# A change to a kernel

A Trainium2 kernel in Tile. Each change is traced through the code before it is run; then its result is given, and at the end why.

## The inputs

From the reference program:

~~~python
D_MODEL = 2048
BATCH = 1
SEQ = 256
DEPTH = 1
CHUNK = 64
Q_BLOCK = 128
PLE_DIM = 256
NORM_EPS = 1e-6
RW_HEADS = 16
RW_HEAD_DIM = 64
RW_WIDTH = RW_HEADS * RW_HEAD_DIM
RW_DECAY_LORA = 64
RW_A_LORA = 64
RW_GATE_LORA = 160
RW_GN_EPS = 64e-5
RW_COLS = 3 * RW_WIDTH + RW_DECAY_LORA + RW_A_LORA + RW_GATE_LORA
RW_SPLITS = (RW_WIDTH, 2 * RW_WIDTH, 3 * RW_WIDTH, 3 * RW_WIDTH + RW_DECAY_LORA, 3 * RW_WIDTH + RW_DECAY_LORA + RW_A_LORA)
MLA_HEADS = 8
MLA_Q_RANK = 512
MLA_KV_RANK = 512
MLA_NOPE = 128
MLA_ROPE = 64
MLA_V = 128
MLA_COLS = MLA_Q_RANK + MLA_KV_RANK + MLA_ROPE
ROPE_BASE = 10000.0
GATE_COLS = 2 * D_MODEL
IN_COLS = RW_COLS + MLA_COLS + GATE_COLS
D_FF = 5632
CONV_W = 3
kernel_name = 'hybrid_rwkv7_mla_convffn_block'
~~~

The reference program's inputs, by name, type and shape:

~~~text
x: float32 [1, 256, 2048]
p: float32 [1, 1, 256, 256]
positions: int32 [1, 256]
pre_mix_norm: float32 [1, 2048]
w_in: float32 [1, 2048, 8544]
rw_mu: float32 [1, 3360]
rw_w0: float32 [1, 1024]
rw_w2: float32 [1, 64, 1024]
rw_a0: float32 [1, 1024]
rw_a2: float32 [1, 64, 1024]
rw_g2: float32 [1, 160, 1024]
rw_k_k: float32 [1, 1024]
rw_k_a: float32 [1, 1024]
rw_r_k: float32 [1, 16, 64]
rw_lnx_w: float32 [1, 1024]
rw_lnx_b: float32 [1, 1024]
mla_q_norm: float32 [1, 512]
mla_w_q_up: float32 [1, 512, 1536]
mla_kv_norm: float32 [1, 512]
mla_w_kv_up: float32 [1, 512, 2048]
w_branch_rw: float32 [1, 1024, 2048]
w_branch_mla: float32 [1, 1024, 2048]
w_out: float32 [1, 2048, 2048]
post_mix_norm: float32 [1, 2048]
pre_ffn_norm: float32 [1, 2048]
w_up: float32 [1, 2048, 11264]
conv_w: float32 [1, 3, 11264]
conv_b: float32 [1, 11264]
w_down: float32 [1, 5632, 2048]
post_ffn_norm: float32 [1, 2048]
w_ple: float32 [1, 256, 2048]
w_ple_gate: float32 [1, 2048, 2048]
ple_norm: float32 [1, 2048]
~~~

## The kernel

This version passes the check below. Parts that the changes do not touch are left out, as marked.

~~~python
from contextlib import ExitStack, nullcontext
import numpy as np
import concourse.bass as bass
import concourse.tile as tile
from concourse import mybir
F32 = mybir.dt.float32
F32R = mybir.dt.float32r
I32 = mybir.dt.int32
AF = mybir.ActivationFunctionType
ALU = mybir.AluOpType
AX = mybir.AxisListType
PSUM = bass.MemoryType.PSUM
P = 128
T = 256
D = 2048
KB = D // P
C = 64
NCH = T // C
NPAIR = 8
NFF = 44
WC = 1024
NH = 8
DS = float(np.exp(-0.5))
STEP, SUB = 2.4, 1.56
NONE, READY, FREE, HOLD, AHEAD, TAIL = 0, 2, 3, 5, 6, 7
INV_FREQ = [1.0, 0.7498942017555237, 0.5623413324356079, 0.4216965138912201, 0.3162277638912201, 0.23713737726211548,
# ... lines 27 to 32 left out
_VEC = [("g_pre", 16), ("g_ffn", 16), ("mu", 27), ("w0", 8), ("a0", 8), ("k_k", 8), ("k_a", 8), ("r_k", 8),
# ... lines 34 to 38 left out
NV = _n
LEVELS = [16, 32]
_CST = [("ident", 128), ("bones", 128), ("gmask", 128), ("lm", 64 * 2), ("m16", 4), ("i16", 16),
        ("smask", 256), ("hsel", 2)]
_CSM = [("ones", 128), ("amask", 384), ("rot", 128), ("dup", 128), ("duprot", 128), ("swap", 128), ("tail", 128), ("freq", 1)]
# ... lines 44 to 51 left out
NM = _n
def _consts():
    c, mc = np.zeros((128, NC_), np.float32), np.zeros((128, NM), np.float32)
    def put(k, a):
        d, o = (c, CO) if k in CO else (mc, MO)
        d[:, o[k]:o[k] + a.shape[1]] = a
# ... lines 58 to 93 left out
    put("freq", np.tile(np.array(INV_FREQ, np.float32), 4)[:, None])
    return c, mc
_TWO_PI = 2.0 * np.pi
def _bits(v, n):
    m, e = np.frexp(v)
    return float(np.ldexp(np.floor(m * 2 ** n), e - n))
# ... lines 100 to 103 left out
MAGIC = 12582912.0
PIMAX = 3.1415925
def hybrid_block(tc, A):
    nc = tc.nc
    es = ExitStack()
    mm = nc.tensor.matmul
    act = nc.scalar.activation
    tt = nc.vector.tensor_tensor
    ts = nc.vector.tensor_scalar
    stt = nc.vector.scalar_tensor_tensor
    cp = es.enter_context(tc.tile_pool(name="cp", bufs=1))
    cst = cp.tile([P, NC_], F32, name="cst")
    vec = cp.tile([P, NV], F32, name="vec")
    def V(k, i=0, n=1):
        return vec[:, VO[k] + i:VO[k] + i + n]
    def K(k, i=0, n=128):
        return cst[:, CO[k] + i:CO[k] + i + n]
    st = cp.tile([P, 64], F32, name="st")
    sp = es.enter_context(tc.tile_pool(name="sp", bufs=4))
    wp = es.enter_context(tc.tile_pool(name="wp", bufs=2))
    nch = [0]
    def wchunk(ap, k, keep=None):
        nch[0] += 1
        h, l = [], []
        with tc.high_priority(None if nch[0] > 8 else 0):
            raw = wp.tile([P, WC], F32, name="raw", bufs=3)
            nc.sync.dma_start(raw[:], ap)
            for c in range(0, WC, 512):
                if keep is None:
                    hi = wp.tile([P, 512], F32R, name="hi", bufs=5)
                    lo = wp.tile([P, 512], F32R, name="lo", bufs=5)
                else:
                    hi, lo = keep(c // 512)
                nc.scalar.copy(hi[:], raw[:, c:c + 512])
                tt(out=lo[:], in0=raw[:, c:c + 512], in1=hi[:].bitcast(F32), op=ALU.subtract)
                h.append(hi)
                l.append(lo)
        def cols(s):
            def at(i, c, n):
                c += i * (WC // k)
                return s[c // 512][:, c % 512:c % 512 + n]
            return at
        return cols(h), cols(l)
    def split(hi, lo, src):
        act(hi, src, AF.Copy)
        tt(out=lo, in0=src, in1=hi.bitcast(F32), op=ALU.subtract)
    def fm(ps, hi, lo, cols, mov, first, last):
        n = len(mov)
        for c, col in enumerate(cols):
            o = ps[:, c, :].rearrange("p (a t) -> p a t", a=2)
            for i in range(n):
                f, l = first and i == 0, last and i == n - 1
                h, _, both = mov[i]
                if l:
                    mm(ps[:, c, T:2 * T], lo(i, col, P), h, start=False, stop=False)
                    mm(o, hi(i, col, P), both, start=f, stop=True)
                else:
                    mm(o, hi(i, col, P), both, start=f, stop=False)
                    mm(ps[:, c, T:2 * T], lo(i, col, P), h, start=False, stop=False)
    def fm3(ps, hi, lo, cols, mov, first, last):
        n, m = len(mov), len(cols)
        for i in range(n):
            for c, col in enumerate(cols):
                f, l = first and c == 0 and i == 0, last and c == m - 1 and i == n - 1
                mm(ps[:, c, :], hi(i, col, P), mov[i][:, 0:T], start=f, stop=False)
                mm(ps[:, c, :], hi(i, col, P), mov[i][:, T:2 * T], start=False, stop=False)
                mm(ps[:, c, :], lo(i, col, P), mov[i][:, 0:T], start=False, stop=l)
            yield 1
    def tm(ps, hi, lo, sta, first, last, tok=(0, 1)):
        n = len(sta)
        for i in range(n):
            f, l = first and i == 0, last and i == n - 1
            for t in tok:
                h, x = sta[i][:, t * P:t * P + P], sta[i][:, T + t * P:T + t * P + P]
                for g, b in enumerate(ps[t]):
                    mm(b[:], h, hi(i, g * 512, 512), start=f, stop=False)
                for g, b in enumerate(ps[t]):
                    mm(b[:], h, lo(i, g * 512, 512), start=False, stop=False)
                for g, b in enumerate(ps[t]):
                    mm(b[:], x, hi(i, g * 512, 512), start=False, stop=l)
    RA, RB = 1.681914091, 0.703952253
    def rsqrt(dst, v, w):
        t, p = w
        ts(out=dst.bitcast(I32), in0=v.bitcast(I32), scalar1=-0.5, scalar2=float(0x5F1FFFF9), op0=ALU.mult, op1=ALU.add)
        if dst.shape[1] == 1:
            ts(out=t, in0=dst, scalar1=dst, scalar2=v, op0=ALU.mult, op1=ALU.mult)
        else:
            tt(out=t, in0=dst, in1=dst, op=ALU.mult)
            tt(out=t, in0=t, in1=v, op=ALU.mult)
        stt(out=dst, in0=t, scalar=-RA / RB, in1=dst, op0=ALU.add, op1=ALU.mult)
        if dst.shape[1] == 1:
            ts(out=t, in0=dst, scalar1=dst, scalar2=v, op0=ALU.mult, op1=ALU.mult)
        else:
            tt(out=t, in0=dst, in1=dst, op=ALU.mult)
            tt(out=t, in0=t, in1=v, op=ALU.mult)
        ts(out=p, in0=t, scalar1=-0.375 * RB ** 5, scalar2=1.25 * RB ** 3, op0=ALU.mult, op1=ALU.add)
        tt(out=p, in0=p, in1=t, op=ALU.mult)
        stt(out=dst, in0=p, scalar=-1.875 * RB, in1=dst, op0=ALU.add, op1=ALU.mult)
    def rstd_col(dst, ss, n):
        v = sp.tile([P, 6], F32, name="rv")
        w = dst.shape[1]
        ts(out=v[:, 0:w], in0=ss, scalar1=1.0 / n, scalar2=1e-6, op0=ALU.mult, op1=ALU.add)
        rsqrt(dst, v[:, 0:w], (v[:, 2:2 + w], v[:, 4:4 + w]))
    def to_fm(ptile, dst, rows, gain, kbs):
        for k in range(kbs[0], kbs[1], 2):
            ps = ptile("tr")
            for kb in (k, k + 1):
                o = ps[:, (kb - k) * T:(kb - k) * T + T]
                for t in range(2):
                    nc.tensor.transpose(o[:, t * P:t * P + P], rows[:, t, kb * P:kb * P + P], ident)
                if gain is not None:
                    g = V(gain, kb)
                    a = act(dst[kb][0], o, AF.Copy, scale=g)
                    v = stt(out=dst[kb][1], in0=o, scalar=g, in1=dst[kb][0].bitcast(F32),
                            op0=ALU.mult, op1=ALU.subtract)
            if gain is None:
                o = ps[:].rearrange("p (k t) -> p k t", k=2)
                hi, lo = (two(dst[k][x], dst[k + 1][x]) for x in range(2))
                a = act(hi, o, AF.Copy)
                v = tt(out=lo, in0=o, in1=hi.bitcast(F32), op=ALU.subtract)
        return a, v
    ident = K("ident")
    esp = ExitStack()
    big = es.enter_context(tc.tile_pool(name="big", bufs=1))
    def act_tile(nm, o=lambda k: 0, apart=False):
        t = big.tile([P, KB * 2 * T + 128], F32R, name=nm, tag="act")
        if not apart:
            return [(t[:, x:x + T], t[:, x + T:x + 2 * T], t[:, x:x + 2 * T]) for x in (o(k) + 2 * T * k for k in range(KB))]
        return [(t[:, x:x + T], t[:, T * k:T * k + T],
                 bass.AP(t[:].tensor, t[:, T * k:T * k + T].offset, [t[:].ap[0], [x - T * k, 2], [1, T]]))
                for k, x in ((k, o(k) + KB * T + T * k) for k in range(KB))]
    def two(a, b):
        return bass.AP(a.tensor, a.offset, [a.ap[0], [b.offset - a.offset, 2], a.ap[1]])
    def row_tile(nm, s, shape=None, dt=F32):
        return big.tile(shape or [P, 2, D], dt, name=nm, tag=f"row{s}")
    def y_tile(nm):
        return row_tile(nm, 1, [P, 16 * T + 128], F32R)[:, 8:8 + 16 * T].rearrange("p (b t) -> p b t", b=8)
    uT = act_tile("uT", lambda k: 8)
    psd = esp.enter_context(tc.tile_pool(name="psd", bufs=4, space=PSUM))
    pss = esp.enter_context(tc.tile_pool(name="pss", bufs=2, space=PSUM))
    nsm = [0]
    def small(nm, par=None):
        if par is None:
            par = nsm[0] % 2
            nsm[0] += 1
        return pss.tile([P, 512], F32, name=nm, tag=f"s{par}")
    xT = row_tile("xT", 0, [P, KB, T])
    def x_load(eng, kb, n):
        eng.dma_start(xT[:, kb:kb + n, :], A["xT"][kb // 4].rearrange("p (k t) -> p k t", k=4)[:, kb % 4:kb % 4 + n, :])
    def x_split(kb):
        g = V("g_pre", kb)
        act(uT[kb][0], xT[:, kb, :], AF.Copy, scale=g)
        stt(out=uT[kb][1], in0=xT[:, kb, :], scalar=g, in1=uT[kb][0].bitcast(F32),
            op0=ALU.mult, op1=ALU.subtract)
    def x_part(q):
        x_load(nc.sync, 4 * q, 4)
        for kb in range(4 * q, 4 * q + 4):
            x_split(kb)
    xn = row_tile("xn", 1)
    xr = A["x"].rearrange("(t p) d -> p t d", p=P)
    def stat_part(i):
        t, c = i // 2, slice(i % 2 * 1024, i % 2 * 1024 + 1024)
        x = xn[:, t, c]
        nc.sync.dma_start(x, xr[:, t, c])
        act(x, x, AF.Square, accum_out=st[:, i:i + 1])
    umov = [b[2] for b in uT]
    es_z = ExitStack()
    zp = es_z.enter_context(tc.tile_pool(name="zp", bufs=2, side="right"))
    es_e = ExitStack()
    mp = es_e.enter_context(tc.tile_pool(name="mp", bufs=1))
    def e1(nm, shape=None, dt=F32):
        return mp.tile(shape or [P, T], dt, name=nm, tag="e1", bufs=9)
    def e2(nm, shape=None, dt=F32):
        return mp.tile(shape or [P, 2 * T], dt, name=nm, tag="e2", bufs=17)
    def dense(mov, chunks, kc, ahead=None, cols=(0, P)):
        ps = psd.tile([P, 2, T], F32, name="d")
        n = len(chunks)
        for q, ap in enumerate(chunks):
            if ahead is not None:
                ahead(q)
            hi, lo = early.pop() if early else wchunk(ap, kc)
            yield from fm3(ps, hi, lo, cols, mov[kc * q:kc * q + kc], q == 0, q == n - 1)
        return ps
    def win_duo(i, ahead=None):
        return dense(umov, [A["w_in"][i, q] for q in range(4)], 4, ahead)
    def run(g):
        while True:
            try:
                next(g)
            except StopIteration as e:
                return e.value
    def weave(chains, work, units):
        due = 0.0
        while chains:
            chains = [g for g in chains if next(g, None) is not None]
            due += units
            while due >= 1.0:
                due -= 1.0
                next(work, None)
    def evac(out, ps, **k):
        with tc.high_priority():
            act(out, ps, AF.Copy, **k)
    def rw_mix(ps, i, dst, nb=2):
        with tc.high_priority():
            for c in range(nb):
                act(dst[:, c, :], ps[:, c, :], AF.Copy, scale=omu[:, i + c:i + c + 1])
                stt(out=dst[:, c, 1:T], in0=ps[:, c, 0:T - 1], scalar=V("mu", i + c), in1=dst[:, c, 1:T],
                    op0=ALU.mult, op1=ALU.add)
    def scaled(out, ps, nb=2):
        with tc.high_priority():
            tt(out=out, in0=ps, in1=rsb[:].unsqueeze(1).to_broadcast([P, nb, T]), op=ALU.mult)
    def bcast(col, dst):
        rb = e1("rb", [P, 2, P])
        for t in range(2):
            act(rb[:, t, :], col[:, t:t + 1].to_broadcast([P, P]), AF.Copy)
        rs = small("rs")
        for t in range(2):
            nc.tensor.transpose(rs[:, t * P:t * P + P], rb[:, t, :], ident)
        if dst is None:
            return rs[:, 0:T]
        act(dst, rs[:, 0:T], AF.Copy)
    def latent(duos):
        z = [e2("lat", [P, 2, T]) for h in range(2)]
        pq = small("ssq")
        for h in range(2):
            evac(z[h][:], duos[h][:])
            sq = e2("sq", [P, 2, T])
            act(sq[:], z[h][:], AF.Square)
            for t in range(2):
                for c in range(2):
                    f = h == 0 and t == 0 and c == 0
                    mm(pq[:, 2 * t:2 * t + 2], sq[:, c, t * P:t * P + P], KM("ones", 2), start=f,
                       stop=h == 1 and t == 1 and c == 1)
        return z, pq
    def latent_norm(z, pq, gain):
        s2 = sp.tile([P, 2], F32, name="s2")
        ss = sp.tile([P, 2], F32, name="ss")
        nc.vector.tensor_copy(ss[:], pq[:, 0:4].rearrange("p (t n) -> p t n", t=2)[:, :, 0])
        tt(out=ss[:], in0=ss[:], in1=st[:, 8:10], op=ALU.mult)
        rstd_col(s2[:], ss[:], 512)
        tt(out=s2[:], in0=s2[:], in1=st[:, 6:8], op=ALU.mult)
        rs = bcast(s2, None)
        out = []
        for b in range(4):
            n = e1("latn")
            stt(out=n[:], in0=z[b // 2][:, b % 2, :], scalar=V(gain, b), in1=rs, op0=ALU.mult, op1=ALU.mult)
            o = e2("latm", [P, 2 * T], F32R)
            split(o[:, 0:T], o[:, T:2 * T], n[:])
            out.append(o[:])
        return out
    raw = wp.tile([P, WC], F32, name="raw", bufs=3)
    x_load(nc.sync, 0, 1)
    nc.scalar.dma_start(vec[:, 0:KB], A["vec"][:, 0:KB])
    nc.sync.dma_start(raw[:, 0:512], A["w_in"][1, 0][:, 0:512])
    x_load(nc.scalar, 1, 1)
    nc.sync.dma_start(raw[:, 512:WC], A["w_in"][1, 0][:, 512:WC])
    x_load(nc.scalar, 2, 2)
    nc.vector.memset(st[:, 60:61], 1.0)
    act(st[:, 61:62], st[:, 60:61], AF.Copy)
    h, l = [], []
    for c in range(2):
        x_split(2 * c)
        hi = wp.tile([P, 512], F32R, name="hi", bufs=5)
        lo = wp.tile([P, 512], F32R, name="lo", bufs=5)
        split(hi[:], lo[:], raw[:, 512 * c:512 * c + 512])
        h.append(hi)
        l.append(lo)
        x_split(2 * c + 1)
    early = [[lambda i, c, n, s=s: s[(c + 256 * i) // 512][:, (c + 256 * i) % 512:(c + 256 * i) % 512 + n] for s in (h, l)]]
    cm = mp.tile([P, NM], F32, name="cm")
    def KM(k, n=128, i=0):
        return cm[:, MO[k] + i:MO[k] + i + n]
    def first(q):
        if q:
            x_part(q)
    def second(q):
        if q == 0:
            nc.sync.dma_start(cst[:, 0:P], A["cst"][:, 0:P])
        elif q % 2:
            stat_part(q // 2)
    def third(q):
        if q == 0:
            nc.sync.dma_start(cm[:], A["cm"])
        elif q == 2:
            stat_part(2)
    def fourth(q):
        if q == 0:
            nc.sync.dma_start(vec[:, KB:], A["vec"][:, KB:])
        elif q == 1:
            stat_part(3)
        elif q == 2:
            nc.sync.dma_start(cst[:, P:NC_], A["cst"][:, P:NC_])
    lat = [run(win_duo(1, first)), run(win_duo(2, second)), run(win_duo(3, third))]
    aq = latent(lat[0:2])
    lat.append(run(win_duo(4, fourth)))
    cosT = mp.tile([P, T], F32, name="cosT")
    sinT = mp.tile([P, T], F32, name="sinT")
    pos_i = e1("pos_i", dt=I32)
    nc.scalar.dma_start(pos_i[:], A["positions"].partition_broadcast(P))
    ang = e1("ang")
    nc.vector.tensor_copy(ang[:], pos_i[:])
    ts(out=ang[:], in0=ang[:], scalar1=KM("freq", 1), scalar2=None, op0=ALU.mult)
    def reduce_by(dst, src, period, shift):
        nt = e1("nt")
        ts(out=nt[:], in0=src, scalar1=1.0 / (_TWO_PI * period), scalar2=shift, op0=ALU.mult, op1=ALU.add)
        ts(out=nt[:], in0=nt[:], scalar1=MAGIC, scalar2=None, op0=ALU.add)
        ts(out=nt[:], in0=nt[:], scalar1=MAGIC, scalar2=None, op0=ALU.subtract)
        for i, c in enumerate((PI1, PI2, PI3, PI4)):
            stt(out=dst, in0=nt[:], scalar=-c * period, in1=src if i == 0 else dst, op0=ALU.mult, op1=ALU.add)
    reduce_by(ang[:], ang[:], 16384.0, 0.0)
    red = e1("red")
    reduce_by(red[:], ang[:], 1.0, 0.0)
    ts(out=red[:], in0=red[:], scalar1=PIMAX, scalar2=-PIMAX, op0=ALU.min, op1=ALU.max)
    act(sinT[:], red[:], AF.Sin)
    red2 = e1("red2")
    reduce_by(red2[:], ang[:], 1.0, 0.25)
    ts(out=red2[:], in0=red2[:], scalar1=float(np.pi / 2), scalar2=None, op0=ALU.add)
    ts(out=red2[:], in0=red2[:], scalar1=PIMAX, scalar2=-PIMAX, op0=ALU.min, op1=ALU.max)
    act(cosT[:], red2[:], AF.Sin)
    hw0 = cp.tile([P, 8], F32, name="hw0")
    ha0 = cp.tile([P, 8], F32, name="ha0")
    oka = cp.tile([P, 8], F32, name="oka")
# ... lines 426 to 428 left out
    omu = cp.tile([P, 27], F32, name="omu")
    ts(out=omu[:], in0=V("mu", 0, 27), scalar1=-1.0, scalar2=1.0, op0=ALU.mult, op1=ALU.add)
    for t in range(2):
        tt(out=st[:, 4 + t:5 + t], in0=st[:, 2 * t:2 * t + 1], in1=st[:, 2 * t + 1:2 * t + 2], op=ALU.add)
    rstd_col(st[:, 6:8], st[:, 4:6], D)
    tt(out=st[:, 8:10], in0=st[:, 6:8], in1=st[:, 6:8], op=ALU.mult)
    lora = xn[:, 0, 0:3 * T].rearrange("p (b t) -> p b t", b=3)
    LM = zp.tile([P, 7, T], F32R, name="LM", bufs=1)
    akv = latent(lat[2:4])
    ps = run(dense(umov, [A["w_in1"][q] for q in range(2)], 8, cols=(0,)))
    rsb = mp.tile([P, T], F32, name="rsb")
    bcast(st[:, 6:8], rsb[:])
    cq = latent_norm(*aq, "q_norm")
    zs = e2("zs", [P, 2, T])
    scaled(zs[:, 0:1, :], ps[:, 0:1, :], 1)
    rw_mix(zs, 2, lora[:, 2:3, :], 1)
    zs = e2("zs", [P, 2, T])
    ps = run(win_duo(0))
    ckv = latent_norm(*akv, "kv_norm")
# ... lines 448 to 453 left out
    ts(out=lora[0:32, 2, :], in0=lora[0:32, 2, :], scalar1=0.5, scalar2=0.5, op0=ALU.mult, op1=ALU.add)
    dp, pk = small("dp"), small("kpe")
    mm(dp[:, 0:T], KM("swap"), lora[:, 0, :], start=True, stop=True)
    mm(dp[:, T:2 * T], KM("tail"), lora[:, 2, :], start=True, stop=True)
    mm(pk[:, 0:T], KM("dup"), lora[:, 2, :], start=True, stop=True)
    mm(pk[:, T:2 * T], KM("duprot"), lora[:, 2, :], start=True, stop=True)
    for x in range(2):
        split(LM[64 * x:64 * x + 64, x, :], LM[64 * x:64 * x + 64, 2 + 4 * x, :], lora[64 * x:64 * x + 64, 0, :])
        nc.gpsimd.memset(LM[64 - 64 * x:128 - 64 * x, 2 + 4 * x, :].bitcast(F32), 0.0)
    split(LM[:, 3, :], LM[:, 4, :], lora[:, 1, :])
    act(LM[0:32, 5, :], lora[0:32, 2, :], AF.Copy)
# ... lines 465 to 469 left out
    tt(out=LM[p, 5, :], in0=dp[p, T:2 * T], in1=LM[p, 5, :].bitcast(F32), op=ALU.subtract)
    kpe = [mp.tile([P, T], F32, name=f"kpe{i}") for i in range(2)]
    kp2 = e1("kp2")
    tt(out=kp2[:], in0=pk[:, T:2 * T], in1=sinT[:], op=ALU.mult)
# ... lines 474 to 476 left out
        tt(out=kpe[i][p], in0=pk[p, 0:T], in1=cosT[p], op=ALU.mult)
        tt(out=kpe[i][p], in0=kpe[i][p], in1=kp2[p], op=ALU.add)
    def up2(ap, lat):
        ps = yield from dense(lat, [ap], 4)
        o = e2("upo", [P, 2, T])
        evac(o[:], ps[:])
        return o
    def u_part(q):
        for kb in range(4 * q, 4 * q + 4):
            stt(out=xT[:, kb, :], in0=xT[:, kb, :], scalar=V("g_pre", kb), in1=rsb[:], op0=ALU.mult, op1=ALU.mult)
        for kb in range(4 * q, 4 * q + 4, 2):
            split(*(two(uT[kb][x], uT[kb + 1][x]) for x in range(2)), xT[:, kb:kb + 2, :])
# ... lines 489 to 501 left out
    for g in range(2):
        pv = [[psd.tile([P, 512], F32, name=f"dv{t}", tag="d")] for t in range(2)]
# ... lines 504 to 510 left out
    SC = float(192.0 ** -0.5)
    mix = row_tile("mix", 0, [P, KB, T])
    ymla = y_tile("ymla")
    def attention(h, q, k):
        pr = []
        for qi in range(2):
# ... lines 517 to 523 left out
            m = mp.tile([P, 4], F32, name="m", bufs=4)
# ... lines 525 to 542 left out
        v1 = vt[2 + h // 4][:, (h % 4) * P:(h % 4) * P + P]
        mm(po[:, 0:T], v0, pT[:, 0:T], start=True, stop=False)
        mm(po[:, P:T], v1, pT[:, T:T + P], start=False, stop=True)
        split(ymla[:, h, 0:T], ymla[:, h, T:2 * T], po[:, 0:T])
    def rw_in(q, zz):
        for b in range(3):
            ps = yield from win_duo(5 + 3 * q + b)
            z = zp.tile([P, 2, T], F32, name=f"z{b}")
            rw_mix(ps, 3 + 8 * b + 2 * q, z[:])
            zz.append(z)
# ... lines 553 to 555 left out
    def qk_up(g):
        q = yield from up2(A["w_q"][g], cq)
        k = yield from up2(A["w_kv"][g], ckv)
        qk.append((q, k))
    run(qk_up(0))
    for g in range(4):
        def work(g=g):
            if g < 3:
                yield from qk_up(g + 1)
            for _ in range(12):
                next(rw0, None)
                yield 1
# ... lines 568 to 572 left out
    def branch_mla(j):
        pb = yield from dense(ym, [A["w_bm"][j, q] for q in range(2)], 4)
        evac(mix[:, 2 * j:2 * j + 2, :], pb[:], scale=0.5)
    yrw = y_tile("yrw")
    es_e.close()
    es_e = ExitStack()
    ep = es_e.enter_context(tc.tile_pool(name="ep", bufs=1))
    Xbs, krs = [[ep.tile([P, NCH, 2, C], F32, name=f"{nm}{i}") for i in range(2)] for nm in ("Xb", "kb")]
    for n in Xbs + krs:
        nc.gpsimd.memset(n[:], 0.0)
    rp16 = ep.tile([P, 16, 2 * NCH * 16], F32, name="rp16")
    nc.gpsimd.memset(rp16[:, 15, :], 1.0)
    def bc(ap, n):
        return ap.unsqueeze(1).to_broadcast([P, n, P])
    def rw_pair(J, j, k, r, v):
        par = j % 2
        def e1(nm, shape=None, dt=F32):
            return ep.tile(shape or [P, T], dt, name=nm, tag=f"e1{par}", bufs=7)
        def e2(nm, shape=None, dt=F32):
            return ep.tile(shape or [P, 2 * T], dt, name=nm, tag=f"e2{par}", bufs=3)
        def small(nm):
            return pss.tile([P, 512], F32, name=nm, tag=f"s{par}")
        c4 = lambda ap: ap.rearrange("p (c n) -> p c n", c=NCH)
        lwr = ep.tile([P, 4, P], F32, name="lwr", tag="lwr", bufs=2)
        nc.scalar.dma_start(lwr[:], A["w_lora"][j].rearrange("p (a n) -> p a n", a=4))
        yield NONE, STEP
        lws = ep.tile([P, 2, P], F32R, name="lws", tag="lws", bufs=2)
        act(lws[:], lwr[:, 0:2, :], AF.Copy)
        for x, q in enumerate((slice(64, 128), slice(0, 64))):
            tt(out=lws[q, x, :], in0=lwr[q, x, :], in1=lws[q, x, :].bitcast(F32), op=ALU.subtract)
        pwa = small("pw")
        pw, pa = pwa[:, 0:T], pwa[:, T:2 * T]
        for x, o in enumerate((pw, pa)):
            mm(o, lws[:, x, :], LM[:, x, :], start=x == 0, stop=False)
            mm(o, lws[:, x, :], LM[:, 2 + 4 * x, :], start=False, stop=x == 1)
        yield NONE, STEP
        cs = e1("cs")
        ld = e1("ld")
        act(ld[:], pw, AF.Tanh, bias=hw0[:, j:j + 1], scale=0.5)
        act(ld[:], ld[:], AF.Copy, scale=-0.5 * DS, bias=-0.5 * DS)
        nc.vector.tensor_tensor_scan(cs[:], K("smask", 0, T), ld[:], 0.0, ALU.mult, ALU.add)
        yield NONE, STEP
        a = e1("a")
        act(a[:], pa, AF.Tanh, bias=ha0[:, j:j + 1], scale=0.5)
        act(a[:], a[:], AF.Copy, scale=0.5, bias=0.5)
        yield NONE, STEP
        pp = ep.tile([P, NCH, C + 1], F32, name=f"pp{par}", bufs=2)
        nc.gpsimd.memset(pp[:, :, 0:1], 1.0)
        act(pp[:, :, 1:C + 1], c4(cs[:]), AF.Exp)
        pin = e1("pin")
        act(pin[:], cs[:], AF.Exp, scale=-1.0)
        yield NONE, STEP
        kk = e1("kk")
        act(kk[:], k, AF.Copy, scale=V("k_k", j))
        yield NONE, STEP
        sq = e1("sq1")
        act(sq[:], kk[:], AF.Square)
        pq = small("pq")
        for t in range(2):
            mm(pq[:, 2 * t:2 * t + 2], sq[:, t * P:t * P + P], K("hsel", 0, 2), start=t == 0, stop=t == 1)
        yield NONE, STEP
        nv = sp.tile([P, 4, 4], F32, name="nv")
        ts(out=nv[:, 0, :], in0=pq[:, 0:4], scalar1=1e-24, scalar2=None, op0=ALU.max)
        rsqrt(nv[:, 1, :], nv[:, 0, :], (nv[:, 2, :], nv[:, 3, :]))
        yield NONE, STEP
        rb = e1("rb", [P, 4, C])
        act(rb[:], nv[:, 1, :].unsqueeze(2).to_broadcast([P, 4, C]), AF.Copy)
        nr = small("nr")
        for t in range(2):
            nc.tensor.transpose(nr[:, t * P:t * P + P], rb[:, 2 * t:2 * t + 2, :].rearrange("p h n -> p (h n)"), ident)
        yield NONE, STEP
        tt(out=kk[:], in0=kk[:], in1=nr[:, 0:T], op=ALU.mult)
        yield NONE, STEP
        yield HOLD, STEP
        vw = ep.tile([P, 2, C], F32, name=f"vw{par}", bufs=1)
        nc.gpsimd.tensor_copy(vw[:, 0, :], v[:, 3 * C:4 * C])
        nc.gpsimd.tensor_copy(vw[:, 1, :], v[:, 0:C])
        bk = ep.tile([P, NCH, 3 * C], F32, name=f"bk{par}", bufs=1)
        kr = ep.tile([P, NCH, P], F32, name=f"kr{par}", bufs=1)
        tt(out=kr[:, :, 0:C], in0=c4(kk[:]), in1=pp[:, :, 0:C], op=ALU.mult)
        tt(out=kr[:, :, C:P], in0=c4(r), in1=pp[:, :, 1:C + 1], op=ALU.mult)
        yield NONE, STEP
        be = e1("be")
        tt(out=be[:], in0=kk[:], in1=a[:], op=ALU.mult)
        tt(out=bk[:, :, 0:C], in0=c4(be[:]), in1=c4(pin[:]), op=ALU.mult)
        ts(out=a[:], in0=a[:], scalar1=V("k_a", j), scalar2=oka[:, j:j + 1], op0=ALU.mult, op1=ALU.add)
        yield NONE, STEP
        kp = e1("kp")
        tt(out=kp[:], in0=k, in1=a[:], op=ALU.mult)
        tt(out=bk[:, :, C:2 * C], in0=c4(kp[:]), in1=c4(pin[:]), op=ALU.mult)
        act(bk[64:128, :, 2 * C:3 * C], bk[64:128, :, 0:C], AF.Copy)
        yield NONE, STEP
        rk = e1("rk")
        stt(out=rk[:], in0=r, scalar=V("r_k", j), in1=kp[:], op0=ALU.mult, op1=ALU.mult)
        yield NONE, STEP
        yield NONE, STEP
        pr = small("pr")
        mm(pr[:, 0:T], K("bones"), rk[:], start=True, stop=True)
        bo = e1("bo")
        tt(out=bo[:], in0=v, in1=pr[:, 0:T], op=ALU.mult)
        yield READY, STEP
        gm = ep.tile([P, NCH, 2, 2, C], F32, name=f"gm{par}", bufs=1)
        n = ep.tile([P, NCH, C], F32, name=f"n{par}", bufs=1)
        kb, Xb = krs[par], Xbs[par]
        yield NONE, STEP
        pgs = [small(f"pg{h}") for h in range(2)]
        for c in range(NCH):
            for h in range(2):
                hs = slice(64 * h, 64 * h + 64)
                mm(pgs[h][:, c * P:c * P + P], bk[hs, c, h * C:h * C + 2 * C], kr[hs, c, :], start=True, stop=True)
        for h in range(2):
            hs = slice(64 * h, 64 * h + 64)
            tt(out=gm[:, :, :, h, :], in0=pgs[h][:].rearrange("p (c a n) -> p c a n", c=NCH, a=2),
               in1=K("gmask").rearrange("p (a n) -> p a n", a=2).unsqueeze(1).to_broadcast([P, NCH, 2, C]), op=ALU.mult)
            act(n[hs], gm[hs, :, 0, h, :], AF.Copy)
            act(gm[hs, :, 0, h, :], kr[hs, :, 0:C], AF.Copy)
            nc.gpsimd.tensor_copy(kb[hs, :, h, :], kr[hs, :, C:P])
        yield NONE, STEP
        dm = e1("dm", [P, NCH, C])
        b4 = lambda ap: ap.rearrange("p c (b j) -> p c b j", j=16)
        m16 = K("m16", 0, 4).unsqueeze(1).unsqueeze(3).to_broadcast([P, NCH, 4, 16])
        tt(out=b4(dm[:]), in0=b4(n[:]), in1=m16, op=ALU.mult)
        if par == 0:
            J["dg"] = ep.tile([P, 2, NCH, 16], F32, name="dg", tag="dg", bufs=1)
            J["xc"] = ep.tile([P, 2, NCH, 16], F32, name="xc", bufs=1)
        dg, xc = J["dg"], J["xc"]
        nc.vector.tensor_reduce(out=dg[:, par], in_=dm[:].rearrange("p c (b j) -> p c j b", j=16), axis=AX.X, op=ALU.add)
        yield NONE, STEP
        i16 = K("i16", 0, 16).unsqueeze(1).to_broadcast([P, 2 * NCH, 16])
        if par == 1:
            d8, x8 = [a[:].rearrange("p r c j -> p (r c) j") for a in (dg, xc)]
            act(x8, i16, AF.Copy)
            tt(out=d8, in0=i16, in1=d8, op=ALU.subtract)
        yield NONE, SUB
        for o in range(0, 15, 3):
            if par == 1:
                for i in range(o, o + 3):
                    nc.vector.stream_shuffle(out=rp16[:, i, :], in_=dg[:].rearrange("p r c j -> p (r c j)"),
                                             mask=[i] * 16 + [16 + i] * 16)
            yield NONE, SUB
        for t in range(1, 16):
            if par == 1:
                pd = ep.tile([P, 2 * NCH, 16], F32, name="pd", tag="dg", bufs=1)
                r8 = rp16[:].rearrange("p i (q j) -> p q i j", j=16)
                tt(out=pd[:, :, 0:t + 1], in0=x8[:, :, 0:t + 1], in1=r8[:, :, 0:t + 1, t], op=ALU.mult)
                nc.vector.tensor_reduce(out=x8[:, :, t], in_=pd[:, :, 0:t + 1], axis=AX.X, op=ALU.add)
            yield NONE, SUB
        lgs = ep.tile([P, 3, P], F32R, name="lgs", bufs=2)
        act(lgs[:, 0:2, :], lwr[:, 2:4, :], AF.Copy)
        tt(out=lgs[:, 2, :], in0=lwr[:, 2, :], in1=lgs[:, 0, :].bitcast(F32), op=ALU.subtract)
        tt(out=lgs[32:64, 1, :], in0=lwr[32:64, 3, :], in1=lgs[32:64, 1, :].bitcast(F32), op=ALU.subtract)
        xc = xc[:, par]
        Xc = ep.tile([P, NCH, C], F32, name=f"Xc{par}", bufs=1)
        tt(out=b4(Xc[:]), in0=xc.unsqueeze(2).to_broadcast([P, NCH, 4, 16]), in1=m16, op=ALU.mult)
        yield NONE, STEP
        heads = ((0, slice(0, 64)), (1, slice(64, 128)))
        cc = lambda p: p[:, 0:T].rearrange("p (c n) -> p c n", c=NCH)
        def each(nm, lhsT, rhs):
            ps = small(nm)
            for c in range(NCH):
                for _, hs in heads:
                    mm(ps[hs, c * C:c * C + C], lhsT[hs, c, :], rhs[hs, c, :],
                       start=True, stop=True)
            return cc(ps)
        YH = e2("YH", [P, 2, NCH, C])
        Y, H = YH[:, 0], YH[:, 1]
        nc.vector.transpose(out=Y, in_=Xc[:])
        yield AHEAD, STEP
        for l in range(2):
            ph = each("ph", n, Y)
            tt(out=H, in0=ph, in1=K("lm", l * C, C).unsqueeze(1).to_broadcast([P, NCH, C]), op=ALU.mult)
            yield NONE, STEP
            px = each("px", H, Xc)
            if l == 0:
                py = each("py", Xc, H)
                tt(out=Y, in0=Y, in1=py, op=ALU.subtract)
                tt(out=Xc[:], in0=Xc[:], in1=px, op=ALU.subtract)
            else:
                for h, hs in heads:
                    tt(out=Xb[hs, :, h, :], in0=Xc[hs], in1=px[hs], op=ALU.subtract)
            if l == 0:
                yield NONE, STEP
        yield NONE, STEP
        bt = e2("bt", [P, NCH, 2, C])
        for h in range(2):
            hs = slice(64 * h, 64 * h + 64)
            pb = small("pb")
            for c in range(NCH):
                nc.tensor.transpose(pb[:, c * C:c * C + C], bk[hs, c, h * C:h * C + 2 * C], ident[hs, hs])
            act(bt[:, :, h, :], pb[:, 0:T].rearrange("p (c n) -> p c n", c=NCH), AF.Copy)
        yield FREE, STEP
        sv = e2("sv", [P, NCH, 2, C])
        av = e2("av", [P, NCH, 2, C])
        pv = small("pv")
        for c in range(3):
            nc.tensor.transpose(pv[:, c * P:c * P + P], v[:, c * C:c * C + P], ident)
        nc.tensor.transpose(pv[:, 3 * P:4 * P], vw[:].rearrange("p a n -> p (a n)"), ident)
        p4 = pv[:].rearrange("p (c n) -> p c n", c=NCH)
        for dst in (sv, av):
            act(dst[0:64, :, 1, :], p4[0:64, :, C:P], AF.Copy)
            act(dst[64:128, 1:4, 0, :], p4[64:128, 0:3, 0:C], AF.Copy)
            act(dst[64:128, 0, 0, :], p4[64:128, 3, 0:C], AF.Copy)
        y = e1("y", [P, NCH, C])
        R = ep.tile([P, C], F32, name=f"R{par}", bufs=1)
        lo_, hi_ = slice(0, 64), slice(64, 128)
        for h, hs in heads:
            nc.gpsimd.memset(sv[hs, 0, h, :], 0.0)
        two = lambda ap: ap.rearrange("p h n -> p (h n)")
        yield NONE, STEP
        for c in range(NCH):
            yield NONE, STEP
            pc = small("pc")
            b = lambda i: pc[:, i * P:i * P + P]
            o = lambda i, h, hs: pc[hs, i * P + h * C:i * P + h * C + C]
            mm(b(0), two(gm[:, c, 0]), two(sv[:, c]), start=True, stop=True)
            act(R[lo_, :], o(0, 0, lo_), AF.Copy)
            nc.vector.tensor_copy(R[hi_, :], o(0, 1, hi_))
            yield NONE, STEP
            mm(pc[:, P:P + C], two(Xb[:, c]), R[:], start=True, stop=True)
            act(av[lo_, c, 0, :], o(1, 0, lo_), AF.Copy, scale=-1.0)
            ts(out=av[hi_, c, 1, :], in0=o(1, 0, hi_), scalar1=-1.0, scalar2=None, op0=ALU.mult)
            if c < NCH - 1:
                pC = pp[:, c, C:C + 1]
                s0 = ep.tile([P, 2, C], F32, name=f"s0{par}", bufs=1)
                act(two(s0[:]), two(sv[:, c]), AF.Copy, scale=pC)
            yield NONE, STEP
            mm(b(3), two(kb[:, c]), two(sv[:, c]), start=True, stop=False)
            mm(b(3), two(gm[:, c, 1]), two(av[:, c]), start=False, stop=True)
            if c < NCH - 1:
                mm(b(2), two(bt[:, c]), two(av[:, c]), start=True, stop=True)
                for h, hs in heads:
                    stt(out=sv[hs, c + 1, h, :], in0=o(2, h, hs), scalar=pC[hs], in1=s0[hs, h, :],
                        op0=ALU.mult, op1=ALU.add)
            for h, hs in heads:
                act(y[hs, c, :], o(3, h, hs), AF.Copy)
        yield TAIL, STEP
        gs = sp.tile([P, 5, NCH], F32, name="gs")
        bc4 = lambda ap: ap.unsqueeze(2).to_broadcast([P, NCH, C])
        nc.vector.tensor_reduce(out=gs[:, 0, :], in_=y[:], axis=AX.X, op=ALU.add)
        ts(out=gs[:, 0, :], in0=gs[:, 0, :], scalar1=1.0 / C, scalar2=None, op0=ALU.mult)
        tt(out=y[:], in0=y[:], in1=bc4(gs[:, 0, :]), op=ALU.subtract)
        yield NONE, STEP
        sq = e1("sq1", [P, NCH, C])
        act(sq[:], y[:], AF.Square)
        nc.vector.tensor_reduce(out=gs[:, 1, :], in_=sq[:], axis=AX.X, op=ALU.add)
        ts(out=gs[:, 1, :], in0=gs[:, 1, :], scalar1=1.0 / C, scalar2=64e-5, op0=ALU.mult, op1=ALU.add)
        yield NONE, STEP
        rsqrt(gs[:, 2, :], gs[:, 1, :], (gs[:, 3, :], gs[:, 4, :]))
        for _ in range(3):
            yield NONE, STEP
        tt(out=y[:], in0=y[:], in1=bc4(gs[:, 2, :]), op=ALU.mult)
# ... lines 824 to 832 left out
        tt(out=y[:], in0=y[:], in1=bo[:], op=ALU.add)
# ... lines 834 to 839 left out
        tt(out=y[:], in0=y[:], in1=pg[:, 0:T], op=ALU.mult)
        split(yrw[:, j, 0:T], yrw[:, j, T:2 * T], y[:])
    def gate(i, tag="zt"):
        g = zp.tile([P, 2, T], F32, name="g", tag=tag)
        ps = yield from win_duo(i)
        with tc.high_priority():
            act(g[:], ps[:], AF.Tanh, scale=0.5)
        return g
    def gate_mla(j):
        g = yield from gate(25 + j)
        m = mix[:, 2 * j:2 * j + 2, :]
        stt(out=m, in0=g[:], scalar=1.0, in1=m, op0=ALU.add, op1=ALU.mult)
    grw = []
    TAGS = ["z0", "z1", "z2"] * 2 + ["zt"] * 2
# ... lines 854 to 870 left out
    def duo(q):
        while len(zz[q]) < 3:
            next(work)
        J = {}
        return [rw_pair(J, 2 * q + c, *[z[:, c, :] for z in zz[q]]) for c in range(2)]
    due = 0.0
    cur, nxt, old, mark, free, q = duo(0), [], [], 0, False, 0
    while cur or old:
        if old:
# ... lines 880 to 882 left out
        if cur:
            m = [next(g, None) for g in cur][0]
            if m[0] == AHEAD and q < 3:
                q += 1
                nxt, mark = duo(q), 0
            free = free or m[0] == FREE
            if m[0] == TAIL:
                assert not old
                old, cur = cur, []
        if nxt and mark != READY and (mark != HOLD or free):
            mark = [next(g, None) for g in nxt][0][0]
        if nxt and mark == READY and not cur:
            cur, nxt, free = nxt, [], False
        due += m[1] if m else STEP
        while due >= 1.0:
            due -= 1.0
# ... lines 899 to 902 left out
    pe = es_t.enter_context(tc.tile_pool(name="pe", bufs=1))
    e = pe.tile([P, 2, D], F32, name="e")
    pS = pe.tile([P, 2, 2 * T], F32R, name="pS")
# ... lines 906 to 909 left out
    gtp = es_m.enter_context(tc.tile_pool(name="gtp", bufs=2))
    mixs = es_m.enter_context(tc.tile_pool(name="mxp", bufs=1)).tile([P, KB, 2 * T], F32R, name="mixs")
    yr = [yrw[:, b, :] for b in range(8)]
    for j in range(8):
        g = grw[j]
        pb = run(dense(yr, [A["w_br"][j, q] for q in range(2)], 4))
        d = slice(2 * j, 2 * j + 2)
        t3 = gtp.tile([P, 2, T], F32, name="g3")
        with tc.high_priority():
            tt(out=t3[:], in0=g[:], in1=pb[:], op=ALU.mult)
        (tt if j == 7 else nc.gpsimd.tensor_tensor)(out=t3[:], in0=t3[:], in1=mix[:, d, :], op=ALU.add)
        split(mixs[:, d, 0:T], mixs[:, d, T:2 * T], t3[:])
    es_z.close()
    esp.close()
    SIDE0 = [lambda: None] * 6
    def queued(ins):
        return nullcontext() if ins is None else tc.issue_after(ins.ins)
    def tm_all(pool, w, stat, done, late=0, keep=None, side=(), after=None):
        side = list(side)
        n = w.shape[0] // 2
        q = 0
        for gs, kc in (((0, 1), 1), ((2,), 2), ((3,), 2)):
            ps = [[pool.tile([P, 512], F32, name=f"e{t}" if g == 2 else f"o{t}{g % 3}") for g in gs] for t in range(2)]
            held = []
            for k in range(0, n, kc):
                own = gs == (3,) and k >= n - late
                if side:
                    side.pop(0)()
                with queued(after[q] if after and q < 2 else None):
                    hi, lo = wchunk(w[q], kc, (lambda c, k=k: keep(k - n + late + c)) if own and keep else None)
                q += 1
                a = (ps, hi, lo, [stat(k + c) for c in range(kc)], k == 0, k + kc == n)
                tm(*a, (0,) if own else (0, 1))
                if own:
                    held.append(a)
# ... lines 945 to 950 left out
    def load(dst, src):
        return lambda: nc.sync.dma_start(dst, src)
    def gain_bc(pool, ap, name="gbc"):
        g = pool.tile([P, D], F32, name=name)
        return g, [load(g[:, c:c + 1024], ap[c:c + 1024].partition_broadcast(P)) for c in range(0, D, 1024)]
    def col4(c0):
        return st[:, c0:c0 + 8].rearrange("p (t g) -> p t g", t=2)
    def post(gb, mg, gbc, c0):
        late = []
        def done(t, g, b):
            junk = gb.tile([P, 512], F32, name="junk", bufs=2)
            cs_ = slice(g * 512, g * 512 + 512)
            with tc.high_priority():
                act(junk[:], b[:], AF.Square, accum_out=col4(c0)[:, t, g:g + 1])
                def gained():
                    tt(out=mg[:, t, cs_], in0=b[:], in1=gbc[:, cs_], op=ALU.mult)
                if g < 3:
                    gained()
                else:
                    late.append(gained)
                if len(late) == 2:
# ... lines 972 to 975 left out
    def rstd4(r, c0):
        nc.vector.tensor_reduce(out=r, in_=col4(c0), axis=AX.X, op=ALU.add)
        rstd_col(r, r, D)
    def post_rows(h, mg, c0, dst, gain):
        r = st[:, c0 + 8:c0 + 10]
        for g in range(4):
            cs_ = slice(g * 512, g * 512 + 512)
            for t in range(2):
                i = stt(out=h[:, t, cs_], in0=mg[:, t, cs_], scalar=r[:, t:t + 1], in1=h[:, t, cs_], op0=ALU.mult, op1=ALU.add)
                if g == 0:
                    rows = i
            a, v = to_fm(lambda nm: trp.tile([P, 512], F32, name=nm), dst, h, gain, (4 * g, 4 * g + 4))
            if g == 0:
                order = [rows, v]
        return order + [a]
    trp = es_t.enter_context(tc.tile_pool(name="trp", bufs=2, space=PSUM))
    def embed(pool, gs):
        for g in gs:
            hi, lo = wchunk(A["w_ple"][g], 2)
            ps = [[pool.tile([P, 512], F32, name=f"e{t}")] for t in range(2)]
            tm(ps, hi, lo, [pS[:, 0, :], pS[:, 1, :]], True, True)
            for t in range(2):
                act(e[:, t, g * 512:g * 512 + 512], ps[t][0][:], AF.Copy, scale=0.5)
# ... lines 999 to 1003 left out
    with tc.tile_pool(name="gb", bufs=1) as gb, tc.tile_pool(name="pso", bufs=1, space=PSUM, reuse_waits="tile") as pso:
# ... lines 1005 to 1010 left out
    fp = es_f.enter_context(tc.tile_pool(name="fp", bufs=1))
    f = fp.tile([P, NFF, T], F32, name="f")
    es_g = ExitStack()
    es_g.enter_context(tc.tile_pool(name="pad", bufs=1, side="right")).tile([P, 104], F32, name="pad")
    fsp = es_g.enter_context(tc.tile_pool(name="fs", bufs=4, side="right"))
    gb = es_g.enter_context(tc.tile_pool(name="gb2", bufs=1, side="right"))
    with tc.tile_pool(name="fw", bufs=2) as fw, tc.tile_pool(name="psu", bufs=3, space=PSUM, reuse_waits="tile") as psu:
        u2m = u2
        zc = [fp.tile([P, 2, T + 2], F32, name=f"zc{i}") for i in range(2)]
        for z in zc:
            nc.gpsimd.memset(z[:, :, 0:2], 0.0)
        def conv_sum(j, ps):
            z = zc[j % 2]
            y = fw.tile([P, 2, T], F32, name="cy")
            with tc.high_priority():
                act(y[:], ps[:, :, 0:T], AF.Copy)
                tt(out=z[:, :, 2:T + 2], in0=ps[:, :, T:2 * T], in1=y[:], op=ALU.add)
        def conv(j):
            z = zc[j % 2]
            y = fw.tile([P, 2, T], F32, name="cy")
            tt(out=z[:, :, 2:T + 2], in0=z[:, :, 2:T + 2], in1=u2s[:].unsqueeze(1).to_broadcast([P, 2, T]), op=ALU.mult)
            for c in range(2):
                m = j + NFF * c
                act(y[:, c, :], z[:, c, 2:T + 2], AF.Identity, bias=V("cb", m), scale=V("cw2", m))
                stt(out=y[:, c, :], in0=z[:, c, 1:T + 1], scalar=V("cw1", m), in1=y[:, c, :], op0=ALU.mult, op1=ALU.add)
                stt(out=y[:, c, :], in0=z[:, c, 0:T], scalar=V("cw0", m), in1=y[:, c, :], op0=ALU.mult, op1=ALU.add)
            act(y[:, 0, :], y[:, 0, :], AF.Gelu_apprx_tanh)
            tt(out=f[:, j, :], in0=y[:, 0, :], in1=y[:, 1, :], op=ALU.mult)
        pu = {}
        for n, (j, q) in enumerate([(j, q) for q in range(4) for j in range(3)] + [(j, q) for j in range(3, NFF) for q in range(4)]):
            if q == 0:
                pu[j] = psu.tile([P, 2, 512], F32, name="d")
# ... lines 1043 to 1048 left out
            if (j, q) == (0, 3):
                with queued(rows[2]):
                    for t in range(2):
                        for g in range(4):
                            junk = gb.tile([P, 512], F32, name="junk", bufs=2)
# ... lines 1054 to 1056 left out
            if (j, q) == (3, 0):
                rbr = fp.tile([P, 2, P], F32, name="rbr")
                for t in range(2):
                    act(rbr[:, t, :], r[:, t:t + 1].to_broadcast([P, P]), AF.Copy)
                prb = trp.tile([P, 512], F32, name="tr")
                for t in range(2):
                    nc.tensor.transpose(prb[:, t * P:t * P + P], rbr[:, t, :], ident)
                u2s = fp.tile([P, T], F32, name="u2s")
# ... lines 1065 to 1074 left out
    with tc.tile_pool(name="psw", bufs=1, space=PSUM, reuse_waits="tile") as psw:
        gbc, gl = gain_bc(gb, A["g_pf"])
        gple, gl2 = gain_bc(gb, A["g_pl"], "gple")
        def f_split(kb):
            s = fsp.tile([P, 2 * T], F32R, name="fsplit")
            split(s[:, 0:T], s[:, T:2 * T], f[:, kb, :])
            return s
# ... lines 1082 to 1085 left out
        def gated(t, g, b):
# ... lines 1087 to 1091 left out
            th = gb.tile([P, 512], F32, name="th", tag="junk", bufs=2)
            junk = gb.tile([P, 512], F32, name="junk", bufs=2)
# ... lines 1094 to 1103 left out
        def finish(t):
            r = st[:, 46 + t:47 + t]
            nc.vector.tensor_reduce(out=r, in_=col4(38)[:, t, :], axis=AX.X, op=ALU.add)
            rstd_col(r, r, D)
            for a, n, q in ((0, 1024, nc.sync), (1024, 640, nc.scalar), (1664, 384, nc.sync)):
                o, x = h[:, t, a:a + n], e[:, t, a:a + n]
                stt(out=o, in0=x, scalar=r, in1=o, op0=ALU.mult, op1=ALU.add)
                q.dma_start(orow[:, t, a:a + n], o)
        es_f.close()
        es_f = ExitStack()
        lp = es_f.enter_context(tc.tile_pool(name="late", bufs=1, reuse_waits="tile"))
        late = lp.tile([P, 10, 2, 512], F32R, name="late")
        eg = lp.tile([P, 512], F32, name="eg")
# ... lines 1117 to 1122 left out
def _layout(I):
    A = {}
# ... lines 1125 to 1131 left out
    vec = np.zeros((P, NV), np.float32)
    def cols(k, a):
        a = np.asarray(a).reshape(-1, P).T
        vec[:, VO[k]:VO[k] + a.shape[1]] = a
# ... lines 1136 to 1148 left out
    def stat(w, blocks, kc):
        kb = w.shape[0] // P
        out = np.empty((len(blocks), kb // kc, P, kc, 2, P), np.float32)
        wr = w.reshape(kb // kc, kc, P, w.shape[1])
        for i, b in enumerate(blocks):
            for c in range(2):
                out[i, :, :, :, c, :] = wr[:, :, :, b[c]:b[c] + P].transpose(0, 2, 1, 3)
        return out.reshape(len(blocks), kb // kc, P, kc * 2 * P)
# ... lines 1157 to 1170 left out
    for j in range(8):
        c = slice(j * P, j * P + P)
        wl[j, :, 0], wl[j, :, 1] = np.tile(w2[:, c], (2, 1)), np.tile(a2[:, c], (2, 1))
        wl[j, :, 2], wl[j, 0:96, 3] = g2[0:128, c], np.tile(g2[128:160, c], (3, 1))
# ... lines 1175 to 1185 left out
    A["w_bm"] = stat(f("w_branch_mla"), duo, 4)
    def mov(w):
        r = w.reshape(-1, P, D)
        q = w.reshape(-1, 2, P, D)
        return np.concatenate([r[:, :, 0:1024]] + [q[:, :, :, c:c + 512].transpose(0, 2, 1, 3).reshape(-1, P, 1024)
                                                  for c in (1024, 1536)], 0)
# ... lines 1192 to 1196 left out
def kernel(**inputs):
    import concourse.bacc as bacc
    from concourse.bass_utils import run_bass_kernel_spmd
    arrays = _layout(inputs)
    nc = bacc.Bacc("TRN2", target_bir_lowering=False, num_devices=1)
    A = {k: nc.dram_tensor(f"in_{k}", a.shape, mybir.dt.from_np(a.dtype), kind="ExternalInput").ap()
         for k, a in arrays.items()}
    A["out"] = nc.dram_tensor("out_0", (T, D), F32, kind="ExternalOutput").ap()
    with tile.TileContext(nc) as tc:
        hybrid_block(tc, A)
    r = run_bass_kernel_spmd(nc, [{f"in_{k}": a for k, a in arrays.items()}], core_ids=[0])
    return r.results[0]["out_0"].reshape(1, T, D)
~~~

## The check

Each version is built for the chip and then run in the instruction-level simulator with its race detector on. The run must end, and the outputs must be finite and agree with the reference within bounds. A version can fail by a data race, a semaphore race, a deadlock, NaN or inf, wrong values, a read of memory that it has not written, or a refusal by the build. The simulator fills memory that was never written with NaN and refuses most reads of bytes that still belong to an earlier tile. Tile gives a tile its slot at its first write; tiles of one tag take their slots in the order in which the code first writes them, while other ready work may be reordered; a deadlock over slots is found when the kernel is built.

## Change 1, to the kernel above

~~~diff
--- before.py
+++ after.py
@@ -600,6 +600,7 @@
         act(lws[:], lwr[:, 0:2, :], AF.Copy)
         for x, q in enumerate((slice(64, 128), slice(0, 64))):
             tt(out=lws[q, x, :], in0=lwr[q, x, :], in1=lws[q, x, :].bitcast(F32), op=ALU.subtract)
+        yield NONE, STEP
         pwa = small("pw")
         pw, pa = pwa[:, 0:T], pwa[:, T:2 * T]
         for x, o in enumerate((pw, pa)):
@@ -637,6 +638,7 @@
         yield NONE, STEP
         rb = e1("rb", [P, 4, C])
         act(rb[:], nv[:, 1, :].unsqueeze(2).to_broadcast([P, 4, C]), AF.Copy)
+        yield NONE, STEP
         nr = small("nr")
         for t in range(2):
             nc.tensor.transpose(nr[:, t * P:t * P + P], rb[:, 2 * t:2 * t + 2, :].rearrange("p h n -> p (h n)"), ident)
@@ -664,8 +666,8 @@
         yield NONE, STEP
         rk = e1("rk")
         stt(out=rk[:], in0=r, scalar=V("r_k", j), in1=kp[:], op0=ALU.mult, op1=ALU.mult)
-        yield NONE, STEP
-        yield NONE, STEP
+        for _ in range(3):
+            yield NONE, STEP
         pr = small("pr")
         mm(pr[:, 0:T], K("bones"), rk[:], start=True, stop=True)
         bo = e1("bo")
@@ -747,19 +749,15 @@
                 py = each("py", Xc, H)
                 tt(out=Y, in0=Y, in1=py, op=ALU.subtract)
                 tt(out=Xc[:], in0=Xc[:], in1=px, op=ALU.subtract)
-            else:
-                for h, hs in heads:
-                    tt(out=Xb[hs, :, h, :], in0=Xc[hs], in1=px[hs], op=ALU.subtract)
-            if l == 0:
                 yield NONE, STEP
-        yield NONE, STEP
         bt = e2("bt", [P, NCH, 2, C])
-        for h in range(2):
-            hs = slice(64 * h, 64 * h + 64)
-            pb = small("pb")
+        pb = small("pb").rearrange("p (h c n) -> p h c n", h=2, c=NCH)
+        for h, hs in heads:
             for c in range(NCH):
-                nc.tensor.transpose(pb[:, c * C:c * C + C], bk[hs, c, h * C:h * C + 2 * C], ident[hs, hs])
-            act(bt[:, :, h, :], pb[:, 0:T].rearrange("p (c n) -> p c n", c=NCH), AF.Copy)
+                nc.tensor.transpose(pb[:, h, c, :], bk[hs, c, h * C:h * C + 2 * C], ident[hs, hs])
+        for h, hs in heads:
+            tt(out=Xb[hs, :, h, :], in0=Xc[hs], in1=px[hs], op=ALU.subtract)
+            act(bt[:, :, h, :], pb[:, h], AF.Copy)
         yield FREE, STEP
         sv = e2("sv", [P, NCH, 2, C])
         av = e2("av", [P, NCH, 2, C])
~~~

### Trace

1. Hunks in diff order.
- H1: a `yield NONE, STEP` between the `lws` writes and `pwa = small("pw")`. Tags `lws` (2 slots) and `s{par}` (2 slots).
- H2: a yield between the `rb` copy and `nr = small("nr")`. Tags `e1{par}` and `s{par}`.
- H3: two yields before `pr` become three.
- H4: the `Xb` subtraction leaves the `else` branch and the yield after the loop goes. `pb` changes from one `s{par}` tile per head to one tile for both heads, viewed as `[P, 2, 4, 64]`. All eight transposes come first, then for each head the `Xb` write and the `bt` copy.

2. Marks of the driver loop. The iteration in which `cur` gives AHEAD is 0, and `nxt` runs its step i+1 in iteration i. Steps of `nxt` up to HOLD: lwr 1, lws 2 (new), pw 3, cs 4, a 5, pin 6, kk 7, pq 8, nv 9, rb 10 (new), nr 11, kk*nr 12, HOLD 13. After HOLD come kr 14, be 15, kp 16, rk and its three yields 17 to 19, and READY 20. The old counts were HOLD 11 and READY 17.

3. Steps of `cur` after AHEAD: l=0 `ph` in iteration 1, `px`/`py` in 2, l=1 `ph` in 3, `px`/`pb` with FREE in 4. After FREE come one yield, then 4×3 yields, then TAIL, so TAIL is in iteration 18. HOLD at iteration 12 finds `free` already True. READY comes in iteration 19, one after TAIL. Does `while cur or old` end before `nxt` is taken over? At TAIL `old = cur`, and the printed tail has five more yields after it, so `old` is not empty in iteration 19, and there `mark == READY and not cur` moves `nxt` into `cur`. With `cur` empty `m` keeps a tuple or is None, and both are handled. `assert not old` fires only if the next TAIL overtakes a tail that is far shorter than the READY-to-TAIL stretch. No pair is lost.

4. H1 data. `lws` is written by the `act` and the two `tt` calls and read one step later by the four matmuls. The two pairs take the two slots, and the next two come a whole duo later. `lwr` is read again for `lgs` before AHEAD, ahead of the next `nxt`. Closed.

5. H1 and H4 slots. Tag `s0` has 2 slots. `pwa` of `nxt` is first written in iteration 2, after `px`/`py` of `cur`, and last read at step 5, in iteration 4, after `cur` has emitted `px` and `pb`. That makes three tiles: `pwa`, `px`, `pb`. Does `pb` wait for ever? The reader of `px` is `tt(out=Xb[hs, :, h, :], in0=Xc[hs], in1=px[hs], ...)`. It comes later in the code but needs nothing of `pb`; its earlier `Xb` readers belong to a finished duo. Other ready work may be issued first, so `px` is released and `pb` takes its slot. The `Tanh` on `pa` also depends on nothing of `pb`. No cycle.

6. H2: `rb` is held one step longer, in `e1{par}` with 7 slots. Live around iteration 10: `bo` and `y` of `cur`, and `a`, `pin`, `kk`, `rb` of `nxt`, which is six. Adding `be` later finds `rb` dead. `nr` is written at step 11 and read at step 12, beside one live `pc`: two tiles in `s{par}`. H3 only delays `pr`, which is read in its own step. Both close.

7. H4 `Xb` values. After the loop `px` is the l=1 view `cc(ps)` and `Xc` is unchanged since l=0. The `Xb` blocks written are the same as before, and the first read is `two(Xb[:, c])` after FREE. The off-diagonal blocks keep the memset zero. The subtraction has one PSUM input. Values agree.

8. H4 shapes. `pb[:, h, c, :]` is 64 fp32 columns at offset 256h+64c. The last ends at 256+192+64 = 512, exactly the 2 KiB bank. The input `bk[hs, c, h*C:h*C+2*C]` is 64 partitions by 128 columns, output 128 by 64. `pb[:, h]` is `[P, 4, 64]`, as is `bt[:, :, h, :]`. The rearrange is on the tile instead of on `[:]`; nothing printed shows that refused. Each transpose clears the written bits of the bank but not its data, and nothing accumulates there, so earlier columns survive.

9. H4 array position. For h=0 the operands `bk[0:64, ...]` and `ident[0:64, 0:64]` start at partition 0, so the transposes use the upper row groups. For h=1 they start at partition 64 and use another row tile. Both heads output to all 128 partitions, so they meet in the same bank and in all four quadrants. What separates `nc.tensor.transpose(pb[:, 0, 3, :], ...)` from `nc.tensor.transpose(pb[:, 1, 0, :], ...)`? Both are on TensorE, their columns are disjoint, there is no data dependence, and the copies to `bt` follow all eight.

10. Queue order does not separate them. The Trainium skill's TensorE page has matmuls on distinct row groups running concurrently, with starts about 4 ns apart. Its PSUM page says that different row tiles may not access one bank at the same time, that software must keep them apart, and that two such writes of one tiling mode into one bank × quadrant raise `PSUM_COLLISION` at four or more fp32 columns per matmul. Here each writes 64 columns. Tile gives two TensorE instructions of one bank queue order only, and its remedy is a separate PSUM tile for each row tile.

11. Is the same overlap present elsewhere among the printed lines? `pgs = [small(f"pg{h}") for h in range(2)]` gives each row tile its own bank. In `each`, head 0 writes partitions 0-63 and head 1 writes 64-127, so the quadrants are disjoint. The old `pb` was allocated inside the head loop, and its slot was distinct from or waited on the earlier one. The transposes of `v`, `vw` and `rb` use all 128 partitions. The removed per-head allocation was therefore what kept the two row tiles of `pb` apart.

12. Does an intervening instruction close it? Within a chain the eight transposes are emitted back to back. The scheduler may place another chain's matmul at the boundary, and the pattern recurs for 2 pairs × 4 duos. The suspicion stands.

13. Weighing. The added yields, the late READY, the slot pressure and the moved `Xb` write all hold. The fault to expect is the PSUM bank conflict between head 0's and head 1's transposes in the shared `pb` bank, first met in the first duo. It would be reported before any output is compared. The remaining doubt is whether the detector sees this kind of overlap; without that the values would come out right.

Verdict before the run: it fails with a data race (chance of passing: 17 in 100).

### Result

The version failed with a data race.

~~~text
PsumBankConflict: PSUM bank conflict (core 0): PE WRITE(pb_3628) and the earlier PE WRITE(pb_3628) both use PSUM bank 5, partitions 0-31, and nothing orders them: the earlier instruction is PE instruction #1918 and engine PE is only synchronized with PE instructions through #1886. PSUM collision: two Tensor Engine matmuls from different row tiles (stationary operands at SBUF partitions 0 and 64, tiling mode 64x128) write the same PSUM bank quadrant (partitions 0-127 and 0-127) without ordering. The PE array runs different row tiles of one tiling mode concurrently; on trn2 this is NRT error 1004 (PSUM_COLLISION) at 4 or more fp32 columns per matmul and silently wrong sums at 1-2 columns.
Prior Instruction I-3632 :  PE Matmult out=[dt.float32@pb_3628_set+192:[[512, 128], [1, 64]]] in=[dt.float32@cst_58_set:[[790, 64], [1, 64]], dt.float32@bk0_2735_set+576:[[768, 64], [1, 128]]] start_tensor_calc=True stop_tensor_calc=True is_transpose=True tile_size=(64, 128) tile_position=(0, 0) 
Current Instruction I-3633 :  PE Matmult out=[dt.float32@pb_3628_set+256:[[512, 128], [1, 64]]] in=[dt.float32@cst_58_set+50624:[[790, 64], [1, 64]], dt.float32@bk0_2735_set+49216:[[768, 64], [1, 128]]] start_tensor_calc=True stop_tensor_calc=True is_transpose=True tile_size=(64, 128) tile_position=(64, 0) 
~~~

## Trying a fix

Steps 9 to 11 already found this fault. PE instructions I-3632 (out `+192`, head 0, chunk 3, tile_position (0, 0)) and I-3633 (out `+256`, head 1, chunk 0, tile_position (64, 0)) both write `pb_3628` in bank 5. The repair must give each head its own `pb`.

~~~diff
--- before.py
+++ after.py
@@ -752,11 +752,10 @@
                 yield NONE, STEP
         bt = e2("bt", [P, NCH, 2, C])
-        pb = small("pb").rearrange("p (h c n) -> p h c n", h=2, c=NCH)
         for h, hs in heads:
+            pb = cc(small("pb"))
             for c in range(NCH):
-                nc.tensor.transpose(pb[:, h, c, :], bk[hs, c, h * C:h * C + 2 * C], ident[hs, hs])
-        for h, hs in heads:
+                nc.tensor.transpose(pb[:, c, :], bk[hs, c, h * C:h * C + 2 * C], ident[hs, hs])
             tt(out=Xb[hs, :, h, :], in0=Xc[hs], in1=px[hs], op=ALU.subtract)
-            act(bt[:, :, h, :], pb[:, h], AF.Copy)
+            act(bt[:, :, h, :], pb, AF.Copy)
         yield FREE, STEP
         sv = e2("sv", [P, NCH, 2, C])
~~~

Each head's transposes get their own tile: either another bank, or the same slot after the first head's copy has released it. The merged step and the added yields stay. The new risk is a second `pb` in the two slots of `s{par}` beside `px` and `pwa`. The copy of head 0 needs nothing of head 1, so its slot can always come free. A fault in left-out driver lines, hidden until now, is the remaining doubt. Chance of passing: 85 in 100.

The patched version passed the check.

The run confirms that one `pb` tile per head clears the bank conflict and that the slots of `s{par}` suffice; the patched version was not run on a chip. It cures the fault and keeps the merged step and the added yields, but gives up the shared tile and the emission of all eight transposes first. "The repair must give each head its own `pb`" is too strong: an enforced order between the heads' writes would also do.

## Why change 1 failed

The deciding rule is in both the message and the Trainium skill's PSUM page: different row tiles of one tiling mode may not write one bank quadrant unordered. The message also shows that the queue order of two PE instructions does not count as such an order. Before the change, `pb = small("pb")` stood inside the head loop, so each row tile had its own tile, in another bank or behind a slot wait.

A chip would be harmed too: at 64 fp32 columns per transpose, both sources give error 1004. This kernel was not run on one.

The trace in hindsight. The first forecast was right. Steps 9 and 10 decided it: step 9 named the very pair that the message prints, `pb[:, 0, 3, :]` against `pb[:, 1, 0, :]`, and step 10 gave the row-tile rule. Step 3 leans partly on left-out lines of the driver loop, and step 5 on the scheduler issuing the `px` reader before `pb`. The build produced a program, so the feared slot cycle did not occur, and it did not occur in the patched version either. The detector does see this overlap, which was step 13's doubt. The closing remark of step 13, that without the detector the values would come out right, was not tested by any run.

To carry over. When PSUM tiles are merged, check the SBUF start partition of every matmul or transpose that writes the shared bank: K=64 operands at partitions 0 and 64 are different row tiles, and disjoint columns in the same quadrants do not keep them apart.
